# A change to a kernel

A Trainium2 kernel in Tile. Each change is traced through the code before it is run; then its result is given, and at the end why.

## The inputs

From the reference program:

~~~python
D_MODEL = 1024
BATCH = 1
SEQ = 2048
DEPTH = 1
DEC_BATCH = 8
DEC_SEQ = 4
PAST_LEN = 16384
PAGE_SIZE = 128
D_MIX = D_MODEL
GLA_HEADS = 4
GLA_DV = (D_MIX // 2) // GLA_HEADS
GLA_DK = GLA_DV // 2
GLA_KW = GLA_HEADS * GLA_DK
GLA_VW = GLA_HEADS * GLA_DV
GLA_GATE_RANK = 16
GLA_GATE_TAU = 16.0
SSD_INNER = D_MIX - GLA_VW
SSD_HEAD_DIM = 64
SSD_HEADS = SSD_INNER // SSD_HEAD_DIM
SSD_GROUPS = 2
SSD_STATE = 128
SSD_CONV = 4
SSD_CONV_CH = SSD_INNER + 2 * SSD_GROUPS * SSD_STATE
CHUNK = 64
MEM_LEN = 256
XA_HEADS = 4
XA_HEAD_DIM = D_MODEL // XA_HEADS
D_FF = -(-8 * D_MODEL // (3 * 256)) * 256
IN_SIZES = (GLA_KW, GLA_KW, GLA_VW, GLA_VW, GLA_GATE_RANK, SSD_INNER, SSD_CONV_CH, SSD_HEADS)
IN_COLS = sum(IN_SIZES)
EPS = 1e-6
kernel_name = 'hymba_gla_ssd_xmem_step'
~~~

The reference program's inputs, by name, type and shape:

~~~text
x_prompt: float32 [1, 2048, 1024]
x_sample: float32 [8, 4, 1024]
mem_prompt: float32 [1, 256, 1024]
state_gla: float32 [1, 8, 4, 64, 128]
state_ssm: float32 [1, 8, 8, 64, 128]
state_conv: float32 [1, 8, 3, 1024]
cache_mem_k: float32 [1, 8, 256, 4, 256]
cache_mem_v: float32 [1, 8, 256, 4, 256]
ln_mix_pre: float32 [1, 1024]
ln_mix_post: float32 [1, 1024]
w_in: float32 [1, 1024, 3096]
gla_gate_w2: float32 [1, 16, 256]
gla_gate_b: float32 [1, 256]
gla_norm_w: float32 [1, 128]
ssd_conv_w: float32 [1, 4, 1024]
ssd_conv_b: float32 [1, 1024]
ssd_dt_bias: float32 [1, 8]
ssd_A_log: float32 [1, 8]
ssd_D: float32 [1, 8]
ssd_norm_w: float32 [1, 512]
w_out: float32 [1, 1024, 1024]
ln_xa_pre: float32 [1, 1024]
ln_xa_post: float32 [1, 1024]
mem_norm_w: float32 [1, 1024]
w_xq: float32 [1, 1024, 1024]
w_xk: float32 [1, 1024, 1024]
w_xv: float32 [1, 1024, 1024]
w_xo: float32 [1, 1024, 1024]
ln_ffn_pre: float32 [1, 1024]
ln_ffn_post: float32 [1, 1024]
w_gate: float32 [1, 1024, 2816]
w_up: float32 [1, 1024, 2816]
w_down: float32 [1, 2816, 1024]
~~~

## The kernel

This version passes the check below. Parts that the changes do not touch are left out, as marked.

~~~python
from collections import deque
from contextlib import ExitStack
import numpy as np
import concourse.bass as bass
import concourse.tile as tile
from concourse import mybir
from concourse._compat import with_exitstack
from concourse.masks import make_identity
F32 = mybir.dt.float32
F32R = mybir.dt.float32r
I32 = mybir.dt.int32
AF = mybir.ActivationFunctionType
# ... lines 13 to 15 left out
P = 128
D = 1024
KT = D // P
BT = 512
CH = 128
# ... lines 21 to 23 left out
FT = FF // P
# ... lines 25 to 31 left out
def hymba_kernel(ctx: ExitStack, tc: tile.TileContext, a: dict, o: dict, dbg: dict | None = None):
# ... lines 33 to 37 left out
    const = ctx.enter_context(tc.tile_pool(name="const", bufs=1))
    sctx = ctx.enter_context(ExitStack())
    samp = sctx.enter_context(tc.tile_pool(name="samp", bufs=1, side="right"))
    small = ctx.enter_context(tc.tile_pool(name="small", bufs=4))
    wctx = ctx.enter_context(ExitStack())
    wp = wctx.enter_context(tc.tile_pool(name="wp", bufs=2))
    mx = ctx.enter_context(tc.tile_pool(name="mx", bufs=4, space=PSUM))
    actx2 = ctx.enter_context(ExitStack())
    acc = actx2.enter_context(tc.tile_pool(name="acc", bufs=4, space=PSUM))
# ... lines 47 to 51 left out
    def step(q):
        while q:
# ... lines 54 to 56 left out
            except StopIteration:
                q.popleft()
# ... lines 59 to 67 left out
    NJ = seq // 256
# ... lines 69 to 96 left out
        with tc.high_priority(offset=AHEAD):
# ... lines 98 to 152 left out
    pa1 = lctx.enter_context(tc.tile_pool(name="pa1", bufs=1, reuse_waits="tile"))
    actx = ExitStack()
    def right_pool(name):
        return actx.enter_context(tc.tile_pool(name=name, bufs=1, side="right", reuse_waits="tile"))
# ... lines 157 to 216 left out
    def activations(b):
# ... lines 218 to 232 left out
        for kt in range(KT):
# ... lines 234 to 247 left out
            xh.append(h)
            xl.append(l)
# ... lines 250 to 254 left out
    for _ in tokens(0):
# ... lines 256 to 288 left out
    def memory():
      with ExitStack() as mctx:
        pm = mctx.enter_context(tc.tile_pool(name="pm", bufs=1, side="right"))
# ... lines 292 to 296 left out
        def load(q):
            r = mt_([P, 2, MEM], "memr", bufs=2)
            nc.scalar.dma_start(out=r, in_=a["memT"][q * 2 * P:(q + 1) * 2 * P].rearrange("(k p) m -> p k m", p=P))
            raws.append(r)
# ... lines 301 to 306 left out
        load(0)
        load(1)
        yield
        order = mctx.enter_context(ExitStack())
        order.enter_context(tc.issue_after(last[0].ins))
        ss = mt_([P, 128], "mss")
        for q in range(4):
            parts(q)
            if q < 2:
                load(q + 2)
# ... lines 317 to 331 left out
        for which, weights in enumerate((a["w_xk"], a["w_xv"])):
            for u in range(8):
                _, wh, wl = wload(weights[u], 2, pm if u % 2 else None, raws=pm)
# ... lines 335 to 345 left out
    def quad_sums(i, w):
        pa2 = late["pa2"]
        for u in range(4):
            for c in (slice(0, 256), slice(256, 512)):
# ... lines 350 to 359 left out
                for out, x, y in ((4, 2, 0), (5, 3, 4), (2, 3, 2), (1, 1, 5)):
                    d = nc.vector.tensor_tensor(t[out], t[x], t[y], op=ALU.subtract)
                    if behind is not None:
                        keep_behind(d, behind)
                        behind = None
                for q, at in enumerate((4, 5, 2, 1)):
                    nc.gpsimd.dma_start(out=wX[i, q][:, u, c], in_=t[at])
                yield
    def folds():
        pa2 = late["pa2"]
        def fold_qk(n, h, Kh, Kl):
            pss = [acct() for _ in range(2)]
            _, wh, wl = wload(a["w_xqT"][n, h])
# ... lines 373 to 396 left out
    def last_folds():
# ... lines 398 to 404 left out
        def load(i):
            h, n = divmod(i, 2)
            nc.gpsimd.dma_start(out=z[:, i % 2], in_=a["w_xo"][n, h])
        def split(i):
# ... lines 409 to 417 left out
            if i + 2 < 8:
                load(i + 2)
        load(0)
        load(1)
# ... lines 422 to 425 left out
        for i in range(8):
# ... lines 427 to 430 left out
            pss = [mxt() if i == 7 else acct() for _ in range(2)]
# ... lines 432 to 441 left out
    def block(b):
# ... lines 443 to 456 left out
        def fm(u):
            _, wh, wl = w_first.pop() if w_first else wload(a["w_in_fm"][u])
            pss = [mxt() if has_s and u == 2 else acct() for _ in segs]
# ... lines 460 to 467 left out
        def fm_narrow(u):
# ... lines 469 to 474 left out
            pss = [acct() for _ in segs]
# ... lines 476 to 551 left out
        def gates():
# ... lines 553 to 556 left out
            for j in range(2):
                ps = mxt()
                nc.tensor.matmul(ps, lhsT=w2s[:, j * P:(j + 1) * P], rhs=sps, start=True, stop=True)
                pss.append(ps)
# ... lines 561 to 572 left out
            Rs.append(pa.tile([P, 8, CH], F32R, name="R"))
# ... lines 574 to 576 left out
        side.append(decays())
        step(side)
        side.appendleft(gates())
        def tm(n):
# ... lines 581 to 583 left out
            for u in range(4):
# ... lines 585 to 592 left out
                raws.append(wr)
# ... lines 594 to 619 left out
        if has_s:
            side.append(s_turn(s_z, psv, pa.tile([P, 512], F32, name="xdt")[:NS]))
            drain(back)
            late["pa2"] = right_pool("pa2")
            back.append(folds())
            back.append(quad_sums(0, a["w_out"]))
# ... lines 626 to 647 left out
        def ssd_first(c):
            cs = slice(c * CH, (c + 1) * CH)
            R = Rs[0]
# ... lines 651 to 653 left out
            px = mxt()
            for j in range(4):
                nc.tensor.transpose(px[:, j * P:(j + 1) * P], xc[j][:, cs], ident)
            xdt = pa.tile([P, 512], F32, name="xdt")
            nc.vector.tensor_tensor(v3(xdt), v3(px), dt[:, c * 8:(c + 1) * 8].unsqueeze(2).broadcast_to([P, 8, 64]), op=ALU.mult)
            xD = pa.tile([P, 512], F32, name="xD")
            nc.vector.tensor_tensor(v3(xD), v3(px), Dh.unsqueeze(2).broadcast_to([P, 8, 64]), op=ALU.mult)
# ... lines 661 to 711 left out
        def chunks(first, second, tile0):
# ... lines 713 to 715 left out
            for c in range(NCH):
                if y is not None:
# ... lines 718 to 725 left out
        side.append(chunks(ssd_first, ssd_second, 4))
        step(side)
        pg, psv = tm(1)
        gt = pa2.tile([P, 4, 512], F32, name="gt")
        silus(gt, pg)
# ... lines 731 to 734 left out
        if b + 1 < NB:
            nxt.append(tokens(b + 1))
# ... lines 737 to 798 left out
        def gla_sums(c, am, kt_, room=mxt):
# ... lines 800 to 807 left out
            po = [room(), room()]
# ... lines 809 to 850 left out
        side.append(gla_last() if b + 1 == NB else chunks(gla_first, gla_second, 0))
        step(side)
    back.append(memory())
# ... lines 854 to 863 left out
    def sample_mixer():
      mixS, rsel, rmk = (sm2[n] for n in ("mixS", "rsel", "rmk"))
      with ExitStack() as mctx:
        pm = mctx.enter_context(tc.tile_pool(name="sm", bufs=1, side="right", reuse_waits="tile"))
# ... lines 868 to 893 left out
        def stacked(shape, name, src, at, lo):
            t = mt_(shape, name, F32R)
            for g in at:
# ... lines 897 to 903 left out
        def ahead_of(name, shape, src, bufs=3):
            got = deque()
            def load(r):
                if r < NR:
                    t = mt_(shape, name, bufs=bufs)
                    nc.sync.dma_start(out=t, in_=src[r])
                    got.append(t)
            def state(r):
                if r == 0:
                    load(0)
                load(r + 1)
                return got.popleft()
# ... lines 916 to 934 left out
        def sample_ssd():
# ... lines 936 to 968 left out
            R = mt_([8, 8, NS], "sR")
# ... lines 970 to 1005 left out
            for r0 in range(0, NR, 2):
                for q in range(2):
# ... lines 1008 to 1011 left out
                    for g in range(2):
                        at = 64 * q + 32 * g
                        nc.tensor.matmul(pyn[at:at + 32, 0:256], lhsT=Cm[:, g], rhs=Mr[:, g * 256:(g + 1) * 256],
                                         start=r0 == 0, stop=r0 == NR - 2, tile_position=(0, at))
# ... lines 1016 to 1045 left out
            for r in range(NR):
# ... lines 1047 to 1053 left out
                done.append((r, Mr, ps))
# ... lines 1055 to 1061 left out
        def sample_gla():
# ... lines 1063 to 1066 left out
            for j in range(2):
                ps = mxt()
                nc.tensor.matmul(ps[:, 0:NS], lhsT=w2[:, j * P:(j + 1) * P], rhs=s_sp[0:16], start=True, stop=True)
                pss.append(ps)
# ... lines 1071 to 1141 left out
    def residual(parts, ss, rows, xs, of=None):
        st = small.tile([P, 8], F32, name="st", bufs=2)
        nc.vector.tensor_tensor(st[:rows, 0:1], ss[:rows, 0:1], ss[:rows, 1:2], op=ALU.add)
        rs = rstd_of(st[:rows, 0:1], "rs", D, rows=rows)
# ... lines 1146 to 1152 left out
    def s_proj(units, act, out, ss, gain):
        got = deque()
        def load(i):
            if i < 8:
                w = ps_.tile([P, 1024], F32, name="sraw", bufs=4)
                nc.sync.dma_start(out=w, in_=units[i // 4, i % 4])
                got.append(w)
        for i in range(4):
            load(i)
        yield
        yield
        for n in range(2):
            ps = mxt()
            for u in (0, 2):
                ws = [got.popleft(), got.popleft()]
# ... lines 1168 to 1170 left out
                for i in range(2):
                    load(4 * n + u + 4 + i)
# ... lines 1173 to 1175 left out
            if ss is not None:
# ... lines 1177 to 1180 left out
    def s_T(src, gain, scale):
# ... lines 1182 to 1186 left out
        if gain is not None:
# ... lines 1188 to 1193 left out
    def samples():
        nonlocal ps_
        yield from sample_mixer()
        with tc.tile_pool(name="ps", bufs=1, side="right", reuse_waits="tile") as ps_:
            for st in (s_mix, s_query, s_attend, s_out):
                yield from st()
# ... lines 1200 to 1221 left out
    def s_attend():
# ... lines 1223 to 1225 left out
        def load(i):
            if i < 2 * NR:
                t = ps_.tile([P, 4, MEM], F32, name="sraw", bufs=4)
                nc.sync.dma_start(out=t, in_=a["cache_k"][i // 2].rearrange("p (h e) m -> p e h m", e=2)[:, i % 2])
                got.append(t)
        for i in range(4):
            load(i)
        yield
        for r in range(NR):
            qm = ps_.tile([P, KT, NS], F32, name="sqm", bufs=1)
            nc.vector.tensor_tensor(qm, q, sm2["rmk"][:, r].rearrange("p s t -> p (s t)").unsqueeze(1).broadcast_to([P, KT, NS]), op=ALU.mult)
            for e in range(2):
                kr = got.popleft()
                for hd in range(4):
                    nc.tensor.matmul(psc[32 * hd:32 * hd + 32, 0:MEM], lhsT=qm[:, 2 * hd + e], rhs=kr[:, hd], start=r == 0 and e == 0,
                                     stop=r == NR - 1 and e == 1, tile_position=(0, 32 * hd))
                load(2 * r + e + 4)
            yield
            yield
        nm = small.tile([P, 8], F32, name="nm")
        sm = small.tile([P, 8], F32, name="sm")
        nc.vector.tensor_reduce(nm[:, 0:1], psc[:, 0:MEM], axis=mybir.AxisListType.X, op=ALU.max, negate=True)
        p = ps_.tile([P, MEM], F32, name="sp_", bufs=1)
        nc.scalar.activation(p, psc[:, 0:MEM], AF.Exp, bias=nm[:, 0:1], accum_out=sm[:, 0:1])
        nc.vector.reciprocal(sm[:, 0:1], sm[:, 0:1])
        nc.vector.tensor_scalar(p, p, sm[:, 0:1], None, op0=ALU.mult)
        yield
        ps = mxt()
        for mt in range(2):
            nc.tensor.transpose(ps[:, mt * P:(mt + 1) * P], p[:, mt * P:(mt + 1) * P], ident)
        pT = ps_.tile([P, 8, NS], F32, name="spT", bufs=1)
        nc.vector.tensor_copy(pT, ps[:, 0:256].rearrange("p (k t) -> p k t", t=NS))
        yield
        po = mxt()
        def load(i):
            if i < 2 * NR:
                t = ps_.tile([P, D], F32, name="sraw", bufs=4)
                nc.sync.dma_start(out=t, in_=a["cache_v"][i // 2][:, i % 2])
                got.append(t)
        for i in range(4):
            load(i)
        yield
        for r in range(NR):
            pm_ = ps_.tile([P, 8, NS], F32, name="sqm", bufs=1)
            nc.vector.tensor_tensor(pm_, pT, sm2["rmk"][:, r].rearrange("p s t -> p (s t)").unsqueeze(1).broadcast_to([P, 8, NS]), op=ALU.mult)
            for mt in range(2):
                vr = got.popleft()
                for hd in range(4):
                    nc.tensor.matmul(po[32 * hd:32 * hd + 32, 0:256], lhsT=pm_[:, 4 * mt + hd], rhs=vr[:, hd * 256:(hd + 1) * 256],
                                     start=r == 0 and mt == 0, stop=r == NR - 1 and mt == 1, tile_position=(0, 32 * hd))
                load(2 * r + mt + 4)
            yield
            yield
        ot = ps_.tile([P, MEM], F32, name="sp_", bufs=1)
        nc.vector.tensor_copy(ot, po[:, 0:256])
        yield
        ps = mxt()
        for j in range(2):
            nc.tensor.transpose(ps[:, j * P:(j + 1) * P], ot[:, j * P:(j + 1) * P], ident)
        so = ps_.tile([P, KT, NS], F32, name="sT", bufs=2)
        nc.vector.tensor_copy(so.rearrange("p (h j) t -> p j h t", j=2), ps[:, 0:256].rearrange("p (j h t) -> p j h t", j=2, t=NS))
        sv["oT"] = so
        yield
    def s_out():
        m = ps_.tile([NS, D], F32, name="s_x")
        ss = small.tile([P, 8], F32, name="s_sq", bufs=1)
        yield from s_proj(a["w_xo"], sv["oT"], m, ss, "ln_xa_post")
        residual([m], ss, NS, [sv["h"]])
        nc.scalar.dma_start(out=hXs, in_=m)
        yield
    lctx.close()
    wctx.close()
    pf, praw, pst = (ctx.enter_context(tc.tile_pool(name=n, bufs=1, reuse_waits="tile")) for n in ("pf", "praw", "pst"))
    rctx, xctx = (ctx.enter_context(ExitStack()) for _ in range(2))
# ... lines 1300 to 1306 stand in the diff
    def room4(k):
        return (rp0 if k < 2 else rd or rx).tile([P, 1024], F32R, name=f"e{k}")
    posts = []
    def tick():
        for g in list(posts):
            try:
                next(g)
            except StopIteration:
                posts.remove(g)
    NU = FT // 2
    xp = tc.dram_tile([7, NJ, P, 512], F32, name="xp")
    xps = tc.dram_tile([7, P, 2 * NS], F32, name="xps")
    xq = tc.dram_tile([NJ, P, 2048], F32, name="xq")
    pT = tc.dram_tile([NJ, P, 2048], F32, name="pT")
    aT = tc.dram_tile([NJ, P, NU, 512], F32, name="aT")
    wT = tc.dram_tile([4, P, NU, 512], F32, name="wT")
    yp = tc.dram_tile([NJ, P, 2048], F32, name="yp")
    BLOCKS = [list(range(j, min(j + 3, NJ))) for j in range(0, NJ, 3)]
    PARTS = [(0, 3), (3, 4), (7, 4)]
    AT = {"C11": 0, "C12": 1, "C21": 2, "C22": 3}
    KEEP = {"p0": "C11", "p2": "C12", "p3": "C22"}
    def stage():
        return pst.tile([P, 1024], F32, name="st", bufs=3)
    chain, seen = {}, [None]
    def pin(loose=False):
        traced = nc.cur_bb.bb.instructions
        k = len(traced)
        new = []
        while k and traced[k - 1] is not seen[0]:
            k -= 1
            new.append(traced[k])
        for i in reversed(new):
            if loose or i.engine not in ENGINES or not i.name.startswith("I-"):
                continue
            if i.engine in chain:
                tc.add_manual_dep(i, chain[i.engine], mybir.DependencyInfo(mybir.DependencyClass.NoSync, mybir.DependencyReason.DATA), reason="order of issue")
            chain[i.engine] = i.name
        seen[0] = traced[len(traced) - 1]
    def sums(w, b1, b2, t):
        b = lambda t, i: t[:, i * w:(i + 1) * w]
        nc.vector.tensor_tensor(b(t, 0), b(b2, 0), b(b1, 0), op=ALU.subtract)
        nc.vector.tensor_tensor(b(t, 1), b(b2, 1), b(t, 0), op=ALU.subtract)
        yield
        nc.vector.tensor_tensor(b(b2, 0), b(b2, 1), b(b2, 0), op=ALU.subtract)
        nc.vector.tensor_tensor(b(b1, 1), b(b1, 1), b(t, 1), op=ALU.subtract)
    def pieces(w, b1, b2, t, dst):
        def put(i, t, at):
            nc.gpsimd.dma_start(out=dst(i), in_=t[:, at * w:(at + 1) * w])
        put(0, b1, 0)
        put(1, b1, 1)
        put(5, b2, 1)
        for _ in sums(w, b1, b2, t):
            put(3, t, 0)
            put(2, t, 1)
            yield
        put(4, b2, 0)
        put(6, b1, 1)
    def sample_chunk():
        cw = NS // 2
        w = 4 * cw
        t = [samp2.tile([P, 2 * w], F32, name=f"sx{i}") for i in range(3)]
        for half in range(2):
            h = f(room4(half))
            nc.sync.dma_start(out=h[:cw], in_=hXs[half * cw:(half + 1) * cw])
            yield
            yield
            ss = small.tile([P, 8], F32, name="ss")
            for n in range(2):
                junk = mxt()
                nc.scalar.activation(junk[:cw], h[:cw, n * 512:(n + 1) * 512], AF.Square, accum_out=ss[:cw, n:n + 1])
            nc.vector.tensor_tensor(ss[:cw, 2:3], ss[:cw, 0:1], ss[:cw, 1:2], op=ALU.add)
            rs = rstd_of(ss[:cw, 2:3], "rs", D, rows=cw)
            yield
# ... lines 1380 to 1383 left out
                nc.tensor.transpose(ps[:, kt * cw:(kt + 1) * cw], h[:cw, kt * P:(kt + 1) * P], ident[:cw, :cw])
            yield
            nc.vector.tensor_tensor(t[half][:, 0:2 * w].rearrange("p (k t) -> p k t", t=cw), ps[:, 0:2 * w].rearrange("p (k t) -> p k t", t=cw),
                                    gff.unsqueeze(2).broadcast_to([P, KT, cw]), op=ALU.mult)
        yield from pieces(w, *t, lambda i: xps[i])
    def weight_sums(src, dst, u):
        b1, b2, t = (stage() for _ in range(3))
        for n, b in enumerate((b1, b2)):
            nc.sync.dma_start(out=b, in_=src(n))
        for _ in range(4):
            yield
        for _ in sums(512, b1, b2, t):
            nc.gpsimd.dma_start(out=dst[0][:, u], in_=t[:, 0:512])
            nc.gpsimd.dma_start(out=dst[1][:, u], in_=t[:, 512:1024])
            yield
        nc.gpsimd.dma_start(out=dst[2][:, u], in_=b2[:, 0:512])
        nc.gpsimd.dma_start(out=dst[3][:, u], in_=b1[:, 512:1024])
        yield
    TURN = [0, 1, 3, 2, 5, 4, 6]
    class Unit:
        def __init__(self, src, n):
            self.w = n * P
            self.q = src(praw.tile([P, 2048], F32, name="raw", bufs=2))
            self.t, self.got = {}, {}
        def op(self, out, x, y, o):
            t, q = self.t, self.q
            t[out] = pf.tile([P, 512], F32, name="sum", bufs=2)[:, 0:self.w].rearrange("p (k c) -> p k c", c=P)
            x, y = (q[i] if isinstance(i, int) else t[i] for i in (x, y))
            nc.vector.tensor_tensor(t[out], x, y, op=o)
        def hi(self, i):
            if i == 1:
                self.op("S1", 2, 3, ALU.add)
            if i == 3:
                self.op("S2", "S1", 0, ALU.subtract)
            if i == 2:
                self.op("S4", 1, "S2", ALU.subtract)
            if i == 5:
                self.op("S3", 0, 2, ALU.subtract)
            v = {0: self.q[0], 1: self.q[1], 6: self.q[3]}
            v = v[i] if i in v else self.t[{3: "S1", 2: "S2", 5: "S4", 4: "S3"}[i]]
            w = self.w
            s = pf.tile([P, 1024], F32R, name="s", bufs=4)
            hi, lo = s[:, 0:w], s[:, 512:512 + w]
            h3, l3 = (x.rearrange("p (k c) -> p k c", c=P) for x in (hi, lo))
            nc.scalar.activation(h3, v, AF.Copy)
            self.got[i] = hi, lo
            return lambda: nc.vector.tensor_tensor(l3, v, f(h3), op=ALU.subtract)
    def unit_x(src, j):
        def load(raw):
            nc.sync.dma_start(out=raw, in_=src[j])
            v = raw.rearrange("p (h u e t) -> p h u e t", h=2, e=2, t=P)
            return [v[:, i // 2, :, i % 2] for i in range(4)]
        return Unit(load, 4)
    def unit_g(u, m):
        def load(raw):
            nc.sync.dma_start(out=raw, in_=a["w_gu"][m, u].rearrange("p q c -> p (q c)"))
            return [raw[:, i * 512:(i + 1) * 512].rearrange("p (k c) -> p k c", c=P) for i in range(4)]
        return Unit(load, 4)
    def unit_d(p, j):
        u0, n = PARTS[p]
        def load(raw):
            r = raw[:, 0:n * 512]
            nc.sync.dma_start(out=r, in_=aT[j][:, u0:u0 + n].rearrange("p u c -> p (u c)"))
            v = r.rearrange("p (u e h t) -> p u e h t", e=2, h=2, t=P)
            return [v[:, :, i % 2, i // 2] for i in range(4)]
        return Unit(load, n)
    made = [0]
    inside, spent = {}, set()
    class Pieces:
        def __init__(self, k, loads, w, ahead, wide=False):
            self.k, self.w, self.at, self.full, self.wide = k, w, {}, set(), wide
            self.flat = [(i, n + 1 == len(loads[i]), ld) for i in TURN for n, ld in enumerate(loads[i])]
# ... lines 1456 to 1465 stand in the diff
            i, end, _ = self.flat[self.n]
            engine = nc.gpsimd if self.shared(self.n, end) else nc.vector
            if i not in self.at:
                k = made[0] % 7
                if k in inside and inside[k] not in spent:
                    return
                made[0] += 1
                inside[k] = self.k, i
                r = room(k)
                if self.wide:
                    e = room4(k)
# ... lines 1477 to 1483 stand in the diff
            def smaller():
# ... lines 1485 to 1491 stand in the diff
        def smaller(self):
            if self.lo:
                self.lo()
                self.lo = None
        def step(self):
            self.larger()
            self.smaller()
        def done(self):
            return self.n == len(self.flat)
        def moving(self, i, k):
            if self.wide:
                return [r[k // 2][:, k % 2 * 512:(k % 2 + 1) * 512] for r in self.at[i]]
            return [r[:, k * self.w:(k + 1) * self.w] for r in self.at[i]]
    def pieces_w(k, w, t, u0, n):
        wd = lambda h, e: w[h, u0:u0 + n, :, e * 512:(e + 1) * 512].rearrange("u p c -> p u c")
        ts = lambda i: t[i][:, u0:u0 + n]
        srcs = [wd(0, 0), wd(0, 1), ts(1), ts(0), ts(2), wd(1, 1), ts(3)]
        def part(i, k0, k1):
            def load(t):
                v = t[:, 0:(k1 - k0) * 512]
                nc.sync.dma_start(out=v.rearrange("p (k c) -> p k c", c=512), in_=srcs[i][:, k0:k1])
                return v, lambda r: r[k0 // 2] if n == 4 else r[:, k0 * 512:k1 * 512]
            return load
        cuts = [(0, 2), (2, n)] if n > 2 else [(0, n)]
        return Pieces(k, [[part(i, *c) for c in cuts] for i in range(7)], 512, 3, n == 4)
    def pieces_g(k, blk):
        js = BLOCKS[blk]
        n = len(js)
        ws = NS // 2 if blk == len(BLOCKS) - 1 else 0
        w = n * P + ws
        by = lambda r: r[:, 0:4 * w].rearrange("p (k w) -> p k w", w=w)
        def part(i, n0, n1):
            def load(t):
                v = t[:, 0:(n1 - n0) * 512]
                nc.sync.dma_start(out=v.rearrange("p (j c) -> p j c", c=512), in_=xp[i, js[n0]:js[n0] + n1 - n0].rearrange("j p c -> p j c"))
                return v.rearrange("p (j k c) -> p k j c", k=4, c=P), lambda r: by(r)[:, :, n0 * P:n1 * P].rearrange("p k (j c) -> p k j c", c=P)
            return load
        def sample_part(i):
            def load(t):
                v = t[:, 0:4 * ws]
                nc.sync.dma_start(out=v, in_=xps[i])
                return v.rearrange("p (k c) -> p k c", c=ws), lambda r: by(r)[:, :, n * P:w]
            return load
        cuts = [(0, 2), (2, n)] if n > 2 else [(0, n)]
        return Pieces(k, [[part(i, *c) for c in cuts] + ([sample_part(i)] if ws else []) for i in range(7)], w, 3)
    gain = {}
    later = []
    def gain_row(pool, src):
        gain[src] = pool.tile([P, D], F32, name="ga")
        nc.sync.dma_start(out=gain[src], in_=a[src].broadcast_to([P, D]))
    def rows(j, m):
        return slice((2 * j + m) * P, (2 * j + m + 1) * P)
    def add_rows(t, src):
        nc.gpsimd.dma_start(out=t, in_=src, accum_op=ALU.add)
    def rstd_rows(ss):
        st = small.tile([P, 8], F32, name="sq3", bufs=4)
        nc.vector.tensor_tensor(st[:, 0:1], ss[:, 0:1], ss[:, 1:2], op=ALU.add)
        return rstd_of(st[:, 0:1], "rs", D)
    def scaled(y, rs, ga):
        nc.vector.scalar_tensor_tensor(y, y, rs[:, 0:1], ga, op0=ALU.mult, op1=ALU.mult)
    def pause(n):
        for _ in range(n):
            yield
    def quads(j, post, squares):
        y, ss, both = {}, {}, {}
        def ev(name, ps):
            m, n = divmod(AT[KEEP.get(name, name)], 2)
            if m not in y:
                y[m] = px.tile([P, D], F32, name="y", bufs=5)
                if squares:
                    ss[m] = small.tile([P, 8], F32, name="sq2", bufs=8)
            t = half(y[m])[n]
# ... lines 1564 to 1569 left out
            if squares:
                later.append(lambda: nc.scalar.activation(mxt(), t, AF.Square, accum_out=ss[m][:, n:n + 1]))
            if name in ("C12", "C21"):
                posts.append(post(j, m, y[m], ss.get(m), both))
        return ev
    def turned(u, by=None):
# ... lines 1576 to 1578 left out
        for n in range(2):
            d = half(u)[n]
            if by is None:
# ... lines 1582 to 1588 left out
    def after_rows(j, m, y, ss, ga, x):
        yield
        if x is not None:
            u = px.tile([P, D], F32, name="u", bufs=4)
# ... lines 1593 to 1597 left out
        if x is None:
# ... lines 1599 to 1605 left out
        nc.gpsimd.dma_start(out=(hX if x is not None or j + 1 == NJ else o["y"])[rows(j, m)], in_=y)
        if x is not None:
# ... lines 1608 to 1614 left out
        if x is None:
            u = px.tile([P, D], F32, name="u", bufs=4)
# ... lines 1617 to 1619 left out
    def after_mix(j, m, y, ss, _):
# ... lines 1621 to 1625 left out
    def after_scores(j, m, y, *_):
# ... lines 1627 to 1637 left out
        u = px.tile([P, D], F32, name="u", bufs=4)
# ... lines 1639 to 1649 left out
    def after_values(j, m, y, ss, both):
# ... lines 1651 to 1655 left out
        def put(i, t, at):
            nc.gpsimd.dma_start(out=xp[i, j], in_=t[:, at * 512:(at + 1) * 512])
# ... lines 1658 to 1662 left out
        t, b1 = px.tile([P, D], F32, name="u", bufs=4) if j + 5 >= NJ else stage(), both[0]
        for _ in sums(512, b1, u, t):
# ... lines 1665 to 1670 left out
    def evac_gate(sg, w):
        def ev(name, ps):
            i = AT[KEEP.get(name, name)]
            if i not in sg:
                sg[i] = pg.tile([P, 384], F32, name="sg", bufs=5)
# ... lines 1676 to 1680 left out
            else:
                nc.vector.tensor_tensor(t, ps[:, 0:w], t, op=ALU.add)
                later.append(lambda: nc.scalar.activation(t, t, AF.Silu))
        return ev
    def evac_up(sg, w, blk, u):
        t3 = {}
        js = BLOCKS[blk]
        n = len(js)
        og = pg.tile([P, 1536], F32, name="og")[:, 0:n * 512].rearrange("p (j q c) -> p j q c", q=4, c=P)
        by = lambda x: x[:, 0:n * P].rearrange("p (j c) -> p j c", c=P)
        def ev(name, ps):
            if name in KEEP:
                t = t3[KEEP[name]] = pg.tile([P, 384], F32, name="t", bufs=3)
# ... lines 1694 to 1702 left out
            if w > n * P:
                nc.vector.tensor_tensor(s_f[:, 2 * u + i // 2, i % 2], t[:, n * P:w], s[:, n * P:w], op=ALU.mult)
# ... lines 1705 to 1729 left out
    def evac_d(p, j, y, h, top, stays):
        final = p == len(PARTS) - 1
        ss = [small.tile([P, 8], F32, name="sq2", bufs=8) for _ in range(2)] if final else None
        def ev(name, ps):
            m, n = divmod(AT[KEEP.get(name, name)], 2)
            if m not in y:
                y[m] = pd.tile([P, D], F32, name="y", bufs=6)
# ... lines 1737 to 1746 left out
            elif final and not (h and name == "C21"):
                later.append(lambda: nc.scalar.activation(mxt(), t, AF.Square, accum_out=ss[m][:, n:n + 1]))
            if name in ("C12", "C21"):
                if h:
                    posts.append(after_last(j, m, y[m], ss[m], h[m]))
                elif final:
                    posts.append(after_down(j, m, y[m], ss[m]))
# ... lines 1754 to 1756 left out
    def samples_down():
# ... lines 1758 to 1760 left out
        def load(i):
            if i < len(places):
                n, us = places[i]
                got.append([])
                for c, u in enumerate(us):
                    w = f(room4(2 * (i % 3) + c))
                    nc.sync.dma_start(out=w, in_=a["w_down"][n, u])
                    got[-1] += [(2 * u + k, w[:, k * 512:(k + 1) * 512]) for k in range(2)]
        load(0)
        yield
        load(1)
        for i, (n, us) in enumerate(places):
# ... lines 1773 to 1775 left out
            load(i + 2)
            if us[0] == 0:
                ps = mxt()
            for g, (kt, w) in enumerate(got.popleft()):
                nc.tensor.matmul(ps[32 * g:32 * g + 32], lhsT=s_f[:, kt].rearrange("p h t -> p (h t)"), rhs=w,
                                 start=kt < 4, stop=kt >= FT - 4, tile_position=(0, 32 * g))
            yield
            if us[-1] + 1 < NU:
                continue
            if n == 0:
                m = pd.tile([P, D], F32, name="m")[:NS]
                gain_row(pd, "ln_ffn_post")
            t = m[:, n * 512:(n + 1) * 512]
            fold(t, ps)
            yield
            nc.scalar.activation(ps[:NS], t, AF.Square, accum_out=ss[:NS, n:n + 1])
            yield
            yield
            nc.vector.tensor_tensor(t, t, half(gain["ln_ffn_post"])[n][:NS], op=ALU.mult)
        h = pd.tile([P, D], F32, name="y", bufs=6)[:NS]
        nc.sync.dma_start(out=h, in_=hXs)
        yield
        yield
        residual([m], ss, NS, [h])
        yield
        nc.sync.dma_start(out=o["ys"], in_=m[:NS])
        yield
    passes = [(kind, 0, list(range(NJ))) for kind in "osv"]
    passes += [("g", b, [(u, m) for u in range(NU) for m in range(2)]) for b in range(len(BLOCKS))]
    passes += [("d", p, list(range(NJ))[::-1 if p % 2 else 1]) for p in range(len(PARTS))]
    RATES = {"o": (0, 9), "s": (0, 9), "v": (0, 0), "g": (6, 4), "d": (0, 10)}
    rate, due = [0, 0], [0, 0]
    aux = deque()
    flat2 = lambda w: w.rearrange("n u p k c -> n u p (k c)")
    work = [(k, g, len(gs) - n) for k, (_, _, gs) in enumerate(passes) for n, g in enumerate(gs)]
    begins = [n == 0 or work[n - 1][0] != k for n, (k, _, _) in enumerate(work)]
    XG, GD = 3, 3 + len(BLOCKS)
    def pieces_of(k):
        kind, i, _ = passes[k]
        if kind == "g":
            return pieces_g(k, i)
        if kind == "d":
            return pieces_w(k, a["w_down"], wT, *PARTS[i])
        return pieces_w(k, *{"o": (a["w_out"], wX[0]), "s": (flat2(wqk), wX[1]), "v": (flat2(wvo), wX[2])}[kind], 0, 4)
    units = {}
    def load_unit(n):
        if n < len(work):
            k, g, _ = work[n]
            kind, i, _ = passes[k]
            units[n] = unit_g(*g) if kind == "g" else unit_d(i, g) if kind == "d" else unit_x({"o": mixT, "s": xq, "v": pT}[kind], g)
    def enter(k):
        nonlocal pg, pd
        kind, i, _ = passes[k]
        rate[:] = RATES[kind]
        if kind == "o":
            gain_row(px, "ln_mix_post")
            for u in range(4):
                aux.append(weight_sums(lambda n, u=u: flat2(wqk)[n, u], wX[1], u))
        if kind == "s":
            for u in range(4):
                aux.append(weight_sums(lambda n, u=u: flat2(wvo)[n, u], wX[2], u))
        if kind == "v":
            gain_row(px, "ln_xa_post")
        if kind == "g":
            if i == 0:
                rctx.close()
                pg = fctx.enter_context(tc.tile_pool(name="pg", bufs=1, reuse_waits="tile"))
                pg.tile([P, 1536], F32, name="og")
            for u in range(NU):
                if u % (len(BLOCKS) - 1) == i:
                    aux.append(weight_sums(lambda n, u=u: a["w_down"][n, u], wT, u))
            if i + 1 == len(BLOCKS):
                aux.append(samples_down())
        if kind == "d" and i == 0:
            fctx.close()
# ... lines 1851 to 1856 stand in the diff
        samp2 = ctx.enter_context(tc.tile_pool(name="samp2", bufs=1, side="right", reuse_waits="tile"))
        samp2.tile([P, 56], F32, name="pad")
        sm2["mixS"] = samp2.tile([P, 8, NS], F32, name="mixS")
        sm2["rsel"] = samp2.tile([NS, NR], F32, name="rsel")
        sm2["rmk"] = samp2.tile([P, NR, NR, 4], F32, name="rmk")
        s_f = samp2.tile([P, FT, 2, NS // 2], F32, name="s_f")
# ... lines 1863 to 1869 stand in the diff
        if kind == "g" and i + 2 == len(BLOCKS):
            pin()
# ... lines 1872 to 1877 stand in the diff
        if n:
            first.insert(0 if begins[n] and k in (XG, GD) else 1, (n - 1, 6))
        order += first + [(n, i) for i in TURN[1:6]]
    order.append((len(work) - 1, 6))
    NAMES = {0: "p0", 1: "C11", 2: "p2", 3: "p3", 4: "C22", 5: "C12", 6: "C21"}
    fctx = ctx.enter_context(ExitStack())
    seen[0] = nc.cur_bb.bb.instructions[len(nc.cur_bb.bb.instructions) - 1]
    ahead_ = 4
    lo = [None]
    def part(e):
        if lo[0]:
            lo[0]()
            lo[0] = None
            n, i = order[e - 1]
            if i == 6:
                load_unit(n + 2)
        if e < len(order):
            n, i = order[e]
            lo[0] = units[n].hi(i)
    ends = deque([last_folds()])
    step(ends)
    coming = None
    parted = 0
    for what in "sFsFsLFsFsFUsUFsUFsUPPFPPs":
        if what == "F":
            step(ends)
        elif what == "s":
            step(side)
        elif what == "L":
            now = pieces_of(0)
            load_unit(0)
            load_unit(1)
        elif what == "U":
            now.step()
        else:
            part(parted)
            parted += 1
    assert next(side[0], None) is None and len(side) == 1
    finish_a()
    actx2.close()
    accA = ctx.enter_context(tc.tile_pool(name="accA", bufs=2, space=PSUM))
    accB = ctx.enter_context(tc.tile_pool(name="accB", bufs=1, space=PSUM))
    accC = ctx.enter_context(tc.tile_pool(name="accC", bufs=1, space=PSUM))
    rp = ctx.enter_context(tc.tile_pool(name="rp", bufs=1, reuse_waits="tile"))
    for k in range(2, 7):
# ... lines 1923 to 1928 stand in the diff
    def on_top(n):
        k, _, left = work[n]
        kind, p, _ = passes[k]
        return kind == "d" and not begins[n] and (p + 1 == len(PARTS) or p > 0 and left == 1)
    for e, (n, i) in enumerate(order):
        k, g, left = work[n]
        kind, b, gs = passes[k]
        if i == 0:
            cur = n
            if begins[n]:
                if coming:
                    now, coming = coming, None
                enter(k)
            held[n] = now
            w = now.w
            if kind == "g":
                if g[1] == 0:
                    sg = {}
                evs[n] = evac_gate(sg, w) if g[1] == 0 else evac_up(sg, w, b, g[0])
            elif kind == "d":
                h = {}
                if n + 1 == len(work):
                    for m in range(2):
                        h[m] = stage()
                        nc.sync.dma_start(out=h[m], in_=hX[rows(g, m)])
                top = n in ys
                y = ys.pop(n, {})
                stays = left == 1 and b + 1 < len(PARTS)
                if stays:
                    ys[n + 1] = y
                evs[n] = evac_d(b, g, y, h, top, stays)
            else:
                evs[n] = quads(g, *{"o": (after_mix, True), "s": (after_scores, False), "v": (after_values, True)}[kind])
# ... lines 1962 to 1967 stand in the diff
                ys[n + 1][m] = pd.tile([P, D], F32, name="y", bufs=6)
                nc.sync.dma_start(out=ys[n + 1][m], in_=yp[work[n + 1][1]][:, m * D:(m + 1) * D])
        nt = PARTS[b][1] if kind == "d" else 4
        w = held[n].w
        if i == 0:
            banks[n, "A"] = accA.tile([P, 512], F32, name="accA")
        if i == 1:
            banks[n, "B"] = accB.tile([P, 512], F32, name="accB")
        if i == 3:
            banks[n, "C"] = accC.tile([P, 512], F32, name="accC")
        ps = banks[n, {1: "B", 3: "C", 5: "C"}.get(i, "A")]
        while i not in held[n].full:
            held[n].step()
        sh, sl = units[n].got[i]
        start = i in (0, 1, 3)
        for kt in range(nt):
            ks = slice(kt * P, (kt + 1) * P)
            three(ps[:, 0:w], sh[:, ks], sl[:, ks], *held[n].moving(i, kt), start and kt == 0, kt == nt - 1, not start)
        if left == 1:
            spent.add((k, i))
        evs[n](NAMES[i], ps)
        p = coming if work[cur][2] == 1 else now if begins[cur] else None
        if p:
            p.larger()
        todo, later[:] = list(later), []
        for fn in todo:
            fn()
        part(e + ahead_)
        tick()
        if p:
            p.smaller()
        if kind == "d" or not coming and now.done() and (k != XG or samp2):
            due[1] += rate[1]
            while due[1] >= 10:
                due[1] -= 10
                step(aux)
        pin()
        due[0] += rate[0]
        while due[0] >= 10:
            due[0] -= 10
            step(back)
        pin(True)
        if samp2 is None and k == XG and not posts:
            leave_attention()
    while posts:
        tick()
    drain(aux)
    pin()
def _fm(w):
    k, n = w.shape
    return np.ascontiguousarray(w.reshape(k // P, P, n // P, P).transpose(2, 1, 0, 3)).reshape(n // P, P, k)
def _tm(w):
    k, n = w.shape
    return np.ascontiguousarray(w.reshape(k // 256, 2, P, n // 512, 512).transpose(3, 0, 2, 1, 4)).reshape(n // 512, k // 256, P, 1024)
def _quads(w):
    k, n = w.shape
    return np.ascontiguousarray(w.reshape(2, k // 256, P, n // 256, 2, P).transpose(3, 2, 4, 0, 1, 5)).reshape(n // 256, P, 4, k // 2)
def _cols(g):
    return np.ascontiguousarray(g.reshape(-1, P).T)
def layout(i):
    f32 = np.float32
    w = i["w_in"][0]
    cut = np.cumsum([256, 256, 512, 512, 16, 512, 1024])
    wq, wk, wv, wg, wr, wz, wx, wd = np.split(w, cut, axis=1)
    spec = np.zeros((D, P), f32)
    spec[:, 0:16] = wr
    spec[:, 32:40] = wd
    sk = i["cache_mem_k"][0]
    cols = {
        "gmix": _cols(i["ln_mix_pre"][0]), "gxa": _cols(i["ln_xa_pre"][0]), "gff": _cols(i["ln_ffn_pre"][0]), "gmem": _cols(i["mem_norm_w"][0]),
        "gate_b": _cols(i["gla_gate_b"][0]), "glaw": i["gla_norm_w"][0].reshape(P, 1),
        "convw": i["ssd_conv_w"][0].reshape(4, 8, P).transpose(2, 1, 0).reshape(P, 32), "convb": _cols(i["ssd_conv_b"][0]),
        "dtb": np.broadcast_to(i["ssd_dt_bias"], (P, 8)), "alog": np.broadcast_to(i["ssd_A_log"], (P, 8)),
# ... lines 2041 to 2070 left out
def kernel(**inputs):
# ... lines 2072 to 2077 left out
    for name, v in layout(inputs).items():
        arr = np.ascontiguousarray(v)
        arrays[f"in_{name}_dram"] = arr
        ins[name] = nc.dram_tensor(f"in_{name}_dram", arr.shape, mybir.dt.from_np(arr.dtype), kind="ExternalInput").ap()
    for name, shape in out_shapes(seq).items():
        outs[name] = nc.dram_tensor(f"out_{name}_dram", shape, F32, kind="ExternalOutput").ap()
# ... lines 2084 to 2088 left out
~~~

## The check

Each version is built for the chip and then run in the instruction-level simulator with its race detector on. The run must end, and the outputs must be finite and agree with the reference within bounds. A version can fail by a data race, a semaphore race, a deadlock, NaN or inf, wrong values, a read of memory that it has not written, or a refusal by the build. The simulator fills memory that was never written with NaN and refuses most reads of bytes that still belong to an earlier tile. Tile gives a tile its slot at its first write; tiles of one tag take their slots in the order in which the code first writes them, while other ready work may be reordered; a deadlock over slots is found when the kernel is built.

## Change 1, to the kernel above

~~~diff
--- before.py
+++ after.py
@@ -1300,7 +1300,7 @@
     rp0 = ctx.enter_context(tc.tile_pool(name="rp0", bufs=1, reuse_waits="tile"))
     rp = rx = px = None
     RW = 1536
-    pg = pd = samp2 = s_f = rd = None
+    pg = pd = samp2 = s_f = rd = pst2 = None
     PLACE = [0, 1, 6, 5, 4, 3, 2]
     def room(k):
         return (rp0 if k < 2 else rp).tile([P, 2 * RW], F32R, name=f"r{PLACE[k]}")
@@ -1456,10 +1456,10 @@
             self.n, self.lo, self.q = 0, None, deque()
             for _ in range(ahead):
                 self.load()
-        def load(self):
+        def load(self, room=stage):
             n = self.n + len(self.q)
             if n < len(self.flat):
-                self.q.append(self.flat[n][2](stage()))
+                self.q.append((*self.flat[n][2](room()), room is stage))
         def larger(self):
             if self.n == len(self.flat):
                 return
@@ -1477,7 +1477,7 @@
                     self.at[i] = [r[:, c * 1024:(c + 1) * 1024] for c in range(2)], [r[:, 2048:3072], e]
                 else:
                     self.at[i] = r[:, 0:RW], r[:, RW:2 * RW]
-            v, at = self.q.popleft()
+            v, at, again = self.q.popleft()
             hi, lo = (at(r) for r in self.at[i])
             nc.scalar.activation(hi, v, AF.Copy)
             self.n += 1
@@ -1485,7 +1485,8 @@
                 engine.tensor_tensor(out=lo, in0=v, in1=f(hi), op=ALU.subtract)
                 if end:
                     self.full.add(i)
-                self.load()
+                if again:
+                    self.load()
             self.lo = smaller
         def shared(self, n, end):
             return end and self.k == GD
@@ -1851,6 +1852,8 @@
             pd = ctx.enter_context(tc.tile_pool(name="pd", bufs=1, reuse_waits="tile"))
             pd.tile([P, D], F32, name="m")
             pd.tile([P, D], F32, name="ga")
+            for _ in range(4):
+                now.load(lambda: pd.tile([P, D], F32, name="y", bufs=6))
     def leave_attention():
         nonlocal samp2, s_f
         xctx.close()
@@ -1863,7 +1866,7 @@
         back.append(samples())
         back.append(sample_chunk())
     def before_loads(k):
-        nonlocal rd
+        nonlocal rd, pst2
         kind, i, _ = passes[k]
         if kind != "g" or i + 1 < len(BLOCKS):
             drain(aux)
@@ -1872,6 +1875,7 @@
             drain(back)
             pin(True)
             rd = ctx.enter_context(tc.tile_pool(name="rd", bufs=1, side="right", reuse_waits="tile"))
+            pst2 = fctx.enter_context(tc.tile_pool(name="pst2", bufs=1, reuse_waits="tile"))
     order = []
     for n, (k, _, _) in enumerate(work):
         first = [(n, 0)]
@@ -1923,6 +1927,9 @@
         rp.tile([P, 2 * RW], F32R, name=f"r{k}")
     rx = rctx.enter_context(tc.tile_pool(name="rx", bufs=1, reuse_waits="tile"))
     px = xctx.enter_context(tc.tile_pool(name="px", bufs=1, side="right", reuse_waits="tile"))
+    for name, n in (("u", 4), ("y", 3)):
+        for _ in range(n):
+            now.load(lambda: px.tile([P, D], F32, name=name, bufs=4 if name == "u" else 5))
     for _ in range(3):
         now.step()
     evs, banks, held, ys = {}, {}, {}, {}
@@ -1962,6 +1969,9 @@
             if left == 2 and k + 1 < len(passes):
                 before_loads(k)
                 coming = pieces_of(k + 1)
+        if i == 0 and left == 1 and pst2 and k < GD:
+            for _ in range(3):
+                coming.load(lambda: pst2.tile([P, 1024], F32, name="st", bufs=3))
         if i == 2 and n + 1 < len(work) and on_top(n + 1):
             ys[n + 1] = {}
             for m in range(2):
~~~

### Trace

1. Hunks in order.
 - `pst2` joins the list of names set to None.
 - `Pieces.load` takes `room=stage` and queues a third field, `room is stage`.
 - `larger` unpacks that field as `again`.
 - `smaller` reloads only `if again`.
 - `enter`, at the first "d" pass, adds up to four loads into `pd` tag "y" (bufs 6).
 - `before_loads` makes `pst2` nonlocal and opens it on `fctx`, on the left side.
 - Before the loop, four loads go into `px` "u" (bufs 4) and three into `px` "y" (bufs 5).
 - In the loop, at `i == 0 and left == 1`, three loads go into `pst2` "st" (bufs 3, 4 KiB each).

2. Names and shapes. `load` shadows `room` only inside itself; `larger` still calls the outer `room(k)`. Each loader returns a pair, so `(*pair, flag)` has three fields and `v, at, again = self.q.popleft()` matches. All new tiles are `[P, D]` or `[P, 1024]` F32 with D = 1024, the shape of `stage()`. The largest use is `(k1 - k0) * 512` = 1024 columns. The lambdas run at once, so `name` and `pd` are current. `fctx` and `now` are set before their first use. Each new load is a sync DMA from DRAM to SBUF, which the Trainium skill gives as the simple load case. Closed.

3. Can the queue run empty once a load is not repeated? Extras sit behind three stage entries. A stage entry still reloads when consumed, and an extra does not. The queue falls back to three, or to all that is left, and `load` indexes `self.n + len(self.q)`, which stays contiguous. In `smaller`, `self.n += 1` and the pop have both happened. No index is skipped or doubled.

4. First pass, count of loads. `pieces_w(0, ..., 0, 4)` has cuts (0,2),(2,4), so `flat` has 14 entries. The string holds four "U", so four are consumed and seven loaded. The new loop loads 7, 8, 9, 10 into "u" and 11, 12, 13 into "y": exactly 14. The three `now.step()` calls then consume 4, 5, 6 and their reloads find nothing.

5. Are the sources written by then? `TURN` is 0,1,3,2,5,4,6. Entry 7 is the second half of piece 2, `ts(1)` with u 2 to 3. Entries 10 to 13 read `ts(2)` and `ts(3)`. `quad_sums` writes all four q of a given u and c before its `yield`. The earlier version read entry 7 in the first `now.step()`, at this same place with no `back` step between. Whatever had been written for q = 1 by then had been written for q = 2 and 3 too, and the read of a DRAM tile waits for those writes through Tile's tracking.

6. Does a later "y" wait for a reader traced after it? At the loop's start `n` is 7. `p = now if begins[cur]`, so (0,0) consumes 7, (0,1) 8, (0,3) 9, (0,2) 10, (0,5) 11, (0,4) 12. At (1,0) `begins[1]` is false, so nothing; at (0,6) the `while` loop consumes 13.
 Unit 0 takes "y" tile 4 at `p0` and tile 5 at `p3`, in the two untouched slots. Tile 6 comes at (1,0) and can take the slot of entry 11, read at (0,5). Tile 7 comes at (1,3), after 12 and 13 have been read. Every reader a new tile needs is traced earlier, so the issue order that `pin` adds closes no cycle.

7. The same question for "u". The printed first demand is in a post appended no earlier than (0,5). Entries 7 to 10 are consumed by (0,2). All four slots have had both their readers, the activation and the subtraction, traced by then.

8. When does `pst2` exist? NJ is 2048/256 = 8, so `BLOCKS` has three lists, XG = 3 and GD = 6. `i + 2 == len(BLOCKS)` holds for k = 4, so `pst2` opens at the `left == 2` unit of k = 4. The new loop lines then run at `left == 1` for k = 4 and k = 5 only, when `coming` is the next pass. For k below 4 `pst2` is None, and `k < GD` stops later use.

9. At k = 4, `coming` is the g2 pass: js has two members plus a sample part, 14 entries. Entries 3, 4, 5 go into `pst2`. `xps` is written by `sample_chunk`, which sits in `back`, and `drain(back)` precedes the opening. The seven steps (4's last unit) (L,0), (L-1,6), (L,1), (L,3), (L,2), (L,5), (L,4) consume 0 to 6. Room test: entry 4 opens piece 3, whose old occupant is marked in `spent` at (L,3), one step before. The three slots are free again well before k = 5's end.

10. At k = 5 the danger is `fctx.close()` in `enter(GD)`: could a `pst2` tile still be unread then? `coming` has 14 entries (n = 3, cuts (0,2),(2,3)); stage holds 0 to 2 and `pst2` 3 to 5. For GD, `first.insert(0 ...)` puts (L,6) before (d0,0). Entries with `cur` = L are (L,0), (L-1,6), (L,1), (L,3), (L,2), (L,5), (L,4), (L,6): eight.
 Piece 0 needs (5,0) spent, done at (L,0); piece 1 at (L,1); piece 3 at (L,2) after (L,3); piece 2 at (L,4). No early return falls. Entry 3 is read at (L,3), 4 at (L,2), 5 at (L,5), each with its `p.smaller()` in the same trip. All are read before the close.

11. Sources of those loads: `wT` comes from `weight_sums` queued in g0 (even u) and g1 (odd u). `before_loads(4)` drains `aux`, so entries 4 and 5, `ts(0)`, have their writers traced. The rest read inputs.

12. `pd` loads. At `enter(GD)` eight are consumed and 8, 9, 10 are queued as stage entries. Four calls load 11, 12, 13, and the fourth fails `n < len(self.flat)`, so it never calls its lambda. Trips (d0,0), (d0,1), (d0,3), (d0,2), (d0,5), (d0,4) consume 8 to 13. Evacuation takes "y" tile 4 at (d0,0), 5 at (d0,3), 6 at (d1,0), and 7 only at (d1,3), when 11 to 13 have been read. Their bytes came from `pg`/`pst2`, whose tiles have readers traced before (d0,0); `reuse_waits="tile"` is on `pd`. Entries ending a piece use gpsimd, from SBUF to SBUF, which is legal since no PSUM is involved.

13. Space. The printed `pg` tags are og 6144, sg 5×1536 = 7680, t 3×1536 = 4608: 18432 bytes. With `pst2` 12288 that is 30720. `pd`, opened at the same base with `rd` and `samp2` live, holds at least m 4096, ga 4096, y 24576 = 32768. The larger state already fits. Unprinted `pg` tags cannot be checked; the printed ones leave 2048. LIFO order holds: `pst2` was entered after `pg` on the same `fctx`.

14. Semaphores and PSUM: no explicit semaphore, bank or matmul is touched. Loads only move earlier, and Tile orders each DMA with its readers.

15. Weighing. No fault was found. The riskiest access is the d0 pieces in `pst2` just before `fctx.close()`; `p.larger()` on every trip closes it. Left over is space from unprinted `pg` tags. The forecast is that the version passes.

Verdict before the run: it passes the check (chance of passing: 88 in 100).

### Result

The version passed the check. It also gave the right result on a Trainium2 chip.

## Why change 1 passed

A near version deadlocked:

~~~text
DeadlockException: Deadlock detected!
Tile st_23638 (needed by I-23639, InstDMACopy from kernel.py::1512) is waiting for a slot of tag 'st' (without tag= or offset=, a tile's tag is its name) of pool 'pst' (bufs=3); all of that tag's slots are held by st_23568, st_23590, st_23614.
If the tiles on a line above must be live at the same time, raise bufs= for their tag or give some of them another tag.
  line 2094, in kernel: with tile.TileContext(nc) as tc:
~~~

From that version to this one:

~~~diff
--- before.py
+++ after.py
@@ -1460,5 +1460,5 @@
             n = self.n + len(self.q)
             if n < len(self.flat):
-                self.q.append(self.flat[n][2](room()))
+                self.q.append((*self.flat[n][2](room()), room is stage))
         def larger(self):
             if self.n == len(self.flat):
@@ -1478,5 +1478,5 @@
                 else:
                     self.at[i] = r[:, 0:RW], r[:, RW:2 * RW]
-            v, at = self.q.popleft()
+            v, at, again = self.q.popleft()
             hi, lo = (at(r) for r in self.at[i])
             nc.scalar.activation(hi, v, AF.Copy)
@@ -1486,5 +1486,6 @@
                 if end:
                     self.full.add(i)
-                self.load()
+                if again:
+                    self.load()
             self.lo = smaller
         def shared(self, n, end):
@@ -1875,5 +1876,4 @@
             pin(True)
             rd = ctx.enter_context(tc.tile_pool(name="rd", bufs=1, side="right", reuse_waits="tile"))
-        if kind == "g" and i + 1 == len(BLOCKS):
             pst2 = fctx.enter_context(tc.tile_pool(name="pst2", bufs=1, reuse_waits="tile"))
     order = []
~~~

A consumed piece must reload `pst` only if it gave a `pst` slot back. `stage()` is tag "st" with `bufs=3`, and `if again: self.load()` keeps to that: only an entry whose `room is stage` is replaced. The rule comes from the code and the slot message.

In the near version `self.load()` ran after every piece. The first pass is not the place, since all 14 of its pieces are loaded once the added loop has run, and reloads find nothing. The message's DMA is the one in `pieces_w`, whose only other pass with extras is the first "d" pass. There pieces 0 to 2 sit in `pst` and 3 to 5 in `pst2`. Reading 0, 1, 2 reloads 6, 7, 8. Reading piece 3 frees a `pst2` slot, yet asks `stage()` for a fourth tile while 6, 7, 8 wait behind 4 and 5. From there each reload needs the slot of a piece that is read three trips later. The three steps between the message's tile numbers are 22, 24 and 24, as one reload per trip would give, so its tiles are likely four reloads in a row. Which four is not printed; the waiting one is piece 9 or a later one. The message does not print the rest of the cycle.

The near version also opened `pst2` one pass later; that alone was not run. The passing kernel before the change reloaded unconditionally, but every piece then came from `stage()`.

The trace in hindsight. Step 3 decided it: an entry outside `stage` is not repeated, so the queue falls back to three. Steps 6, 10 and 12 add that each borrowed slot has its readers traced before the first tile of its tag that needs that slot, or before `fctx.close()`. The recounts hold: seven loaded and seven added make 14; eight trips before (d0,0); pieces 11 to 13 in `pd`; 30720 against 32768 bytes. Step 13 left unprinted `pg` tags open; the build settles that they fit. Step 7 spoke only of printed posts.

To carry over. When a prefetch queue borrows slots from a second pool, check that consuming a borrowed entry does not ask the first pool for a slot that it has not freed; carry the origin with each entry.
